# A change to a kernel

A Trainium2 kernel in Tile. Each change is traced through the code before it is run; then its result is given, and at the end why.

## The inputs

From the reference program:

~~~python
D_MODEL = 1024
BATCH = 1
SEQ = 1024
DEPTH = 1
GRID_W = 64
CTX_LEN = 256
HEAD_DIM = 128
N_Q_HEADS = 8
N_KV_HEADS = 2
Q_PER_KV = N_Q_HEADS // N_KV_HEADS
Q_BLOCK = 128
ROPE_THETA = 10000.0
GLA_HEADS = 4
GLA_DK = D_MODEL // (2 * GLA_HEADS)
GLA_DV = D_MODEL // GLA_HEADS
GLA_GATE_RANK = 16
GLA_GATE_NORM = 16.0
GLA_CHUNK = 64
D_FF = 4 * D_MODEL
EPS = 1e-6
IN_SIZES = (
    N_KV_HEADS * HEAD_DIM,
    N_KV_HEADS * HEAD_DIM,
    GLA_HEADS * GLA_DK,
    GLA_HEADS * GLA_DV,
    GLA_GATE_RANK,
    GLA_GATE_RANK,
    N_Q_HEADS * HEAD_DIM,
    GLA_HEADS * GLA_DK,
    GLA_HEADS * GLA_DV,
    D_MODEL,
    D_MODEL,
)
N_CTX_GROUPS = 6
D_IN = int(sum(IN_SIZES))
IN_OFFSETS = tuple(int(o) for o in np.cumsum(IN_SIZES)[:-1])
CTX_COLS = int(sum(IN_SIZES[:N_CTX_GROUPS]))
kernel_name = 'hybrid_gqa_gla_dit_layer'
_drawn_inputs = setup_inputs
def setup_inputs(seed: int = 0) -> dict:
    key = jax.random.key(seed)
    ks = jax.random.split(key, 24)
    f32 = jnp.float32
    def nrm(k, shape, scale=1.0):
        return jax.random.normal(k, shape, f32) * scale
    L, D = DEPTH, D_MODEL
    return {
        'x': nrm(ks[0], (BATCH, SEQ, D)),
        'c': nrm(ks[1], (BATCH, D)),
        'ctx': nrm(ks[2], (BATCH, CTX_LEN, D)),
        'c_ctx': nrm(ks[3], (D,)),
        'w_ada': nrm(ks[4], (L, D, 6 * D), 0.5 * D ** -0.5),
        'b_ada': nrm(ks[5], (L, 6 * D), 0.02),
        'norm1': 1.0 + nrm(ks[6], (L, D), 0.02),
        'w_in': nrm(ks[7], (L, D, D_IN), D ** -0.5),
        'q_norm': 1.0 + nrm(ks[8], (L, HEAD_DIM), 0.02),
        'k_norm': 1.0 + nrm(ks[9], (L, HEAD_DIM), 0.02),
        'w_gk_fwd': nrm(ks[10], (L, GLA_GATE_RANK, GLA_HEADS * GLA_DK), GLA_GATE_RANK ** -0.5),
        'b_gk_fwd': nrm(ks[11], (L, GLA_HEADS * GLA_DK), 0.1),
        'w_gk_bwd': nrm(ks[12], (L, GLA_GATE_RANK, GLA_HEADS * GLA_DK), GLA_GATE_RANK ** -0.5),
        'b_gk_bwd': nrm(ks[13], (L, GLA_HEADS * GLA_DK), 0.1),
        'gla_norm': 1.0 + nrm(ks[14], (L, GLA_DV), 0.02),
        'w_br_attn': nrm(ks[15], (L, N_Q_HEADS * HEAD_DIM, D), (N_Q_HEADS * HEAD_DIM) ** -0.5),
        'w_br_gla': nrm(ks[16], (L, GLA_HEADS * GLA_DV, D), (GLA_HEADS * GLA_DV) ** -0.5),
        'w_out': nrm(ks[17], (L, D, D), D ** -0.5),
        'norm2': 1.0 + nrm(ks[18], (L, D), 0.02),
        'w_mlp1': nrm(ks[19], (L, D, D_FF), D ** -0.5),
        'w_mlp2': nrm(ks[20], (L, D_FF, D), D_FF ** -0.5),
    }
def setup_inputs(seed=0):
    import zlib
    import numpy as np
    out = dict(_drawn_inputs(seed))
    spreads = {}
    factors = {'ctx': 5.289,
     'c_ctx': 4.573,
     'norm1': 8.0,
     'q_norm': 32.884,
     'k_norm': 29.904,
     'w_gk_fwd': 3.789,
     'b_gk_fwd': 8.0,
     'w_gk_bwd': 4.127,
     'b_gk_bwd': 8.0,
     'gla_norm': 21.574,
     'norm2': 17.989}
    for name, (base, spread) in spreads.items():
        noise = np.random.default_rng([zlib.crc32(name.encode()), seed]).standard_normal(out[name].shape)
        drawn = base * np.exp(spread * noise) if base else spread * noise
        out[name] = jnp.asarray(drawn.astype(out[name].dtype))
    for name, factor in factors.items():
        out[name] = (out[name] * factor).astype(out[name].dtype)
    return out
~~~

## The kernel

This version passes the check below. Parts that the changes do not touch are left out, as marked.

~~~python
from contextlib import ExitStack
import concourse.bass as bass
import concourse.tile as tile
from concourse import mybir
from concourse.masks import make_identity
F32 = mybir.dt.float32
F32R = mybir.dt.float32r
I32 = mybir.dt.int32
U8 = mybir.dt.uint8
AF = mybir.ActivationFunctionType
ALU = mybir.AluOpType
AX = mybir.AxisListType
PSUM = bass.MemoryType.PSUM
DRAM = bass.MemoryType.DRAM
P = 128
T = 1024
TC = 256
D = 1024
KT = D // P
NT = T // P
HD = 128
DFF = 4096
EPS = 1e-6
# ... lines 24 to 32 stand in the diff
def merge(main, filler, n_main):
    tot = sum(n for n, _ in filler)
    done_m = done_f = 0
    alive = True
    for n, g in filler:
        for _ in g():
            done_f += 1
            while alive and done_m * tot < done_f * n_main:
                try:
                    next(main)
# ... lines 43 to 45 left out
    run_all(main)
def along(filler, extra, n):
    def g():
        for i, _ in enumerate(filler[1]()):
            if i < n:
                next(extra, None)
            yield
    return filler[0], g
class Layer:
    def __init__(self, ctx, tc, a, out, dbg=None):
        self.ctx, self.tc, self.nc, self.a, self.out = ctx, tc, tc.nc, a, out
# ... lines 57 to 63 stand in the diff
        self.n += 1
        return f"{s}_{self.n}"
    def S(self, dt=F32, shape=(P, 1024)):
        return self.sp.tile(list(shape), dt, tag="S", name=self.nm("S"), bufs=NS)
    def G(self, dt=F32, shape=(P, 1024)):
        return self.sp.tile(list(shape), dt, tag="G", name=self.nm("G"), bufs=NG)
    def t(self, tag, shape, dt=F32, bufs=2):
        return self.sp.tile(list(shape), dt, tag=tag, name=self.nm(tag), bufs=bufs)
    def m1(self, dt=F32, shape=(P, 256)):
        return self.t("m1", shape, dt, bufs=10)
    def ty(self):
        return self.t("ty", (P, 16), bufs=14)
    def m2(self, dt=F32, shape=(P, 512)):
        return self.t("m2", shape, dt, bufs=6)
    def ps(self, tag, shape=(P, 512)):
        tag = self.ptag.get(tag, tag)
        return self.pp.tile(list(shape), F32, tag=tag, name=self.nm(tag), bufs=self.pbufs[tag])
    def psum_phase(self, name, bufs):
        self.pbufs = bufs
        self.ptag = {}
        return self.tc.tile_pool(name=name, bufs=1, space=PSUM)
# ... lines 85 to 87 left out
    def move(self, dst, src):
        self.nc.sync.dma_start(dst.bitcast(F32), src.bitcast(F32))
    def rsqrt(self, x, n):
        nc = self.nc
        y = self.ty()
        u = self.ty()
        y, u = y[:, :n], u[:, :n]
        yi = y.bitcast(I32)
        nc.vector.tensor_scalar(yi, x.bitcast(I32), 1, None, op0=ALU.logical_shift_right)
        nc.vector.tensor_scalar(yi, yi, -1, 0x5F3759DF, op0=ALU.mult, op1=ALU.add)
        for _ in range(5):
            nc.vector.tensor_tensor(u, y, y, op=ALU.mult)
            nc.vector.scalar_tensor_tensor(u, u, -0.5, x, op0=ALU.mult, op1=ALU.mult)
            nc.vector.scalar_tensor_tensor(y, u, 1.5, y, op0=ALU.add, op1=ALU.mult)
        return y
    def load_w(self, *srcs):
        w, load = self.begin_w(*srcs)
        for i in range(2):
            load(i)
        return w
    def begin_w(self, *srcs):
        nc = self.nc
        na, nb = srcs[0].shape[1], sum(x.shape[2] for x in srcs)
        hi = self.t("whi", (P, na, nb), F32R)
        lo = self.t("wlo", (P, na, nb), F32R)
        def load(i):
            s = slice(i * na // 2, (i + 1) * na // 2)
            raw = self.t("wraw", (P, na // 2, nb), bufs=2)
            b = 0
            for x in srcs:
                nc.sync.dma_start(raw[:, :, b:b + x.shape[2]], x[:, s, :])
                b += x.shape[2]
            nc.scalar.copy(hi[:, s, :], raw)
            self.lo_engine.tensor_tensor(lo[:, s, :], raw, hi[:, s, :].bitcast(F32), op=ALU.subtract)
        return (hi, lo), load
    def w_in_cols(self, *c0):
        n = 256 // len(c0)
# ... lines 125 to 135 stand in the diff
            self.mm3(out, w[0][:, k, c0:c0 + P], w[1][:, k, c0:c0 + P], ah, al, k == 0, k == len(acts) - 1)
    def tm(self, w, acts, out):
        for k, (ah, al) in enumerate(acts):
            self.mm3(out, ah, al, w[0][:, k, :], w[1][:, k, :], k == 0, k == len(acts) - 1)
    def hilo(self, hi, lo, src):
        self.nc.scalar.copy(hi, src)
        self.nc.vector.tensor_tensor(lo, src, hi.bitcast(F32), op=ALU.subtract)
    def hx(self, t0, n):
        return [(h[:, t0:t0 + n], l[:, t0:t0 + n]) for h, l in self.hxT]
    def hc(self, t0, n):
        return [(self.hcT[0][k // 4][:, k % 4, t0:t0 + n], self.hcT[1][k // 4][:, k % 4, t0:t0 + n]) for k in range(KT)]
    def constants(self):
        nc, cp = self.nc, self.cp
        self.vec = cp.tile([P, NV], F32, name="vec")
        nc.sync.dma_start(self.vec, self.a["vecs"])
        self.ident = cp.tile([P, P], F32, name="ident")
        make_identity(nc, self.ident)
        self.ones = cp.tile([P, P], F32, name="ones")
        nc.vector.memset(self.ones, 1.0)
        self.reset = cp.tile([P, T], U8, name="reset")
        nc.vector.memset(self.reset, 1)
        nc.vector.memset(self.reset.rearrange("p (c t) -> p c t", t=P)[:, :, 0:1], 0)
    def prologue(self):
        nc, a, vec = self.nc, self.a, self.vec
# ... lines 160 to 164 left out
        w_ada = a["w_ada"].rearrange("r (j c) -> r j c", c=D)
# ... lines 166 to 173 left out
        sc = vec[:, V_C:V_C + 16]
        th = self.cp.tile([P, 16], F32, name="th")
        nc.scalar.activation(th, sc, AF.Tanh, scale=0.5)
        nc.vector.tensor_scalar(th, th, 0.5, 0.5, op0=ALU.mult, op1=ALU.add)
# ... lines 178 to 182 left out
        ssq = self.S()
        for k in range(KT):
            if k == 0:
                nc.scalar.activation(ssq, xt[0], AF.Square)
            else:
                sq = self.S()
                nc.scalar.activation(sq, xt[k], AF.Square)
                nc.vector.tensor_tensor(ssq, ssq, sq, op=ALU.add)
        rs, after = self.token_rstd(ssq)
# ... lines 192 to 233 left out
        with self.tc.issue_after(after.ins):
            rb, after = self.on_all(rs)
# ... lines 236 to 246 left out
        def product(k, j):
            w, c, t = (w0, w1)[j // 4], (j // 2 % 2) * P, j % 2 * 512
            h, l = self.hxT[k]
            self.mm3(p[j], w[0][:, k, c:c + P], w[1][:, k, c:c + P], h[:, t:t + 512], l[:, t:t + 512], k == 0, k == KT - 1)
# ... lines 251 to 266 left out
        cn, sink = self.context_norm(), self.gate_sink(0, 0)
# ... lines 268 to 284 left out
    def token_rstd(self, ssq):
        nc = self.nc
        n = ssq.shape[1] // P
        pss = self.ps("a")
        for i in range(n):
            after = nc.tensor.matmul(pss[:, i:i + 1], ssq[:, i * P:(i + 1) * P], self.ones[:, 0:1], start=True, stop=True)
        ms = self.ty()[:, :n]
        nc.vector.tensor_scalar(ms, pss[:, :n], 1.0 / D, EPS, op0=ALU.mult, op1=ALU.add)
        return self.rsqrt(ms, n), after
    def on_all(self, rs):
        nc = self.nc
        rb = []
        for i in range(rs.shape[1]):
            if i % 4 == 0:
                rb.append(self.ps("a"))
            after = nc.tensor.transpose(rb[-1][:, (i % 4) * P:(i % 4 + 1) * P], rs[:, i:i + 1].broadcast_to([P, P]), self.ident)
        return rb, after
# ... lines 302 to 314 left out
        rs, _ = self.token_rstd(ssc)
        rb, _ = self.on_all(rs)
# ... lines 317 to 326 left out
        raw = self.m1(shape=(P, 2, P))
# ... lines 328 to 331 left out
        hi, lo = self.m1(F32R, (P, 2, P)), self.m1(F32R, (P, 2, P))
        nc.scalar.copy(hi, raw)
        nc.gpsimd.tensor_tensor(lo, raw, hi.bitcast(F32), op=ALU.subtract)
# ... lines 335 to 337 left out
        raw = self.m1(shape=(P, KT, 32))
# ... lines 339 to 371 left out
        for s, _ in todo:
# ... lines 373 to 433 left out
        sq = self.m2(shape=(P, 4, HD))
        nc.scalar.activation(sq, kx, AF.Square)
        ss = self.ty()[:, :4]
        nc.vector.tensor_reduce(ss, sq, axis=AX.X, op=ALU.add)
# ... lines 438 to 460 left out
        for cb in range(2):
            yield from self.fm_block(w, cb, sink)
    def fm_block(self, w, cb, sink):
        for th in range(2):
# ... lines 465 to 501 left out
        def sink(cb, th, p):
            if th == 0:
                s[0] = self.S()
            v = s[0][:, th * 512:(th + 1) * 512]
            self.nc.scalar.activation(v, p, AF.Tanh, scale=0.5)
            if th == 1:
                self.nc.gpsimd.tensor_scalar(s[0], s[0], 0.5, 0.5, op0=ALU.mult, op1=ALU.add)
                self.nc.sync.dma_start(self.sg[which][2 * c + cb], s[0])
# ... lines 510 to 519 left out
        A, Ab = self.G(), self.m1(shape=(P, NT, 32))
# ... lines 521 to 612 left out
        ss = self.ty()[:, :NT]
# ... lines 614 to 640 left out
    def proj_go(self, h):
        nc = self.nc
        def g():
# ... lines 644 to 646 left out
            def finish():
# ... lines 648 to 652 left out
                for f in range(2):
                    if tp % 2 == 0:
                        gt[f] = (self.m2(F32R), self.m2(F32R))
                    hi, lo = (x[:, (tp % 2) * 256:(tp % 2 + 1) * 256] for x in gt[f])
                    src = pt[:, f * 256:(f + 1) * 256]
# ... lines 658 to 662 left out
            def sink(tp, p):
                if pend:
                    finish()
                th = self.m2(shape=(P, 2, 256))
                pv = p.rearrange("p (a d) -> p a d", d=256)
                nc.scalar.activation(th, pv, AF.Tanh, scale=0.5)
                nc.vector.scalar_tensor_tensor(th, th, 1.0, pv, op0=ALU.add, op1=ALU.mult)
                for i in range(2):
                    c = 2 * tp + i
                    nc.vector.scalar_tensor_tensor(th[:, i, :], o[c // 4][:, c % 4, :], r[:, c:c + 1], th[:, i, :], op0=ALU.mult, op1=ALU.mult)
                pend.append((tp, th))
# ... lines 674 to 677 left out
    def proj_v(self):
        def g():
            vx = [(self.G(F32R, (P, 4, 256)), self.G(F32R, (P, 4, 256))) for _ in range(2)]
            def sink(tp, p):
                hi, lo = (x[:, 2 * (tp % 2):2 * (tp % 2) + 2, :] for x in vx[tp // 2])
                self.hilo(hi, lo, p.rearrange("p (a d) -> p a d", d=256))
                if tp % 2:
                    for j in range(2):
                        self.move(self.vD[tp // 2][j], vx[tp // 2][j])
            yield from self.proj_tm(C_AV, sink)
        return (8, g)
    def rope_tables(self):
        nc, a = self.nc, self.a
        cs = [self.G(shape=(P, NT, HD)) for _ in range(2)]
# ... lines 692 to 703 left out
    def proj_qk(self, c0, rt, done):
# ... lines 705 to 710 left out
        def tail():
            ss = self.ty()
            y = []
            for i in range(2):
                sq = self.G(shape=(P, 8, HD))
# ... lines 716 to 720 left out
            for i in range(2):
                xh = x[i].rearrange("p a (h d) -> p (a h) d", d=HD)
# ... lines 723 to 736 left out
            for h in range(2):
                hi, lo = self.G(F32R), self.G(F32R)
# ... lines 739 to 746 left out
    def proj_k(self):
        def done(h, hi, lo):
            for j, t in enumerate((hi, lo)):
                self.move(self.kD[j][h], t)
        return self.proj_qk(C_AK, self.rt[1], done)
    def proj_q(self, c):
        def done(h, hi, lo):
            for j, t in enumerate((hi, lo)):
                self.move(self.qT[j][2 * c + h], t)
        return self.proj_qk(C_AQ + c * 256, self.rt[0], done)
    def in_projection(self):
        nc = self.nc
        with self.psum_phase("pin", {"g": 4, "a": 4}) as self.pp:
            self.lo_engine = nc.gpsimd
            self.gk, self.gq, self.gv, self.o, self.orstd, self.wg = {}, {}, {}, {}, {}, {}
            w1, sink = self.prologue()
# ... lines 763 to 782 left out
    def kv_load(self, kv):
        new = self.S if kv else self.G
        K = [new(F32R), new(F32R)]
        V = [new(F32R, (P, NT, HD)), new(F32R, (P, NT, HD))]
        for j in range(2):
            self.move(K[j], self.kD[j][kv])
        for j in range(2):
            for i in range(2):
                self.move(V[j][:, 4 * i:4 * i + 4, :], self.vD[i][j][:, :, kv * HD:(kv + 1) * HD])
        return K, V
    def q_load(self, kv, qb):
        q = [self.m2(F32R, (P, 4, P)) for _ in range(2)]
        for j in range(2):
            self.move(q[j], self.qT[j][4 * kv:4 * kv + 4, :, qb * P:(qb + 1) * P].rearrange("h d t -> d h t"))
        return q
    def attention_loads(self):
        self.q0 = self.q_load(0, 0)
        self.kvs = [self.kv_load(0), None]
        self.kc, self.vc = self.S(F32R, (P, 2, 512)), self.S(F32R, (P, 2, 512))
        self.move(self.kc, self.kcD)
        self.move(self.vc, self.vcD)
    def attention(self, tail, gate):
        nc = self.nc
        with self.psum_phase("pat", {"s": 2, "sc": 1, "b": 3}) as self.pp:
# ... lines 807 to 813 stand in the diff
                st["sum"] = self.ty()[:, :8].rearrange("p (h s) -> p h s", s=2)
                st["P"] = []
                nb = self.ty()[:, :4]
                mx = self.ty()[:, :12]
                for h in range(4):
                    main, cx = smain[h % 2], scx[:, (h % 2) * 256:(h % 2 + 1) * 256]
                    for o in (0, 512):
                        d = main[:, o:o + 512]
                        self.mm3(d, q[0][:, h, :], q[1][:, h, :], K[0][:, o:o + 512], K[1][:, o:o + 512], True, True)
                        nc.vector.tensor_reduce(mx[:, 3 * h + o // 512:3 * h + o // 512 + 1], d, axis=AX.X, op=ALU.max)
                        yield
                    d = cx
                    self.mm3(d, q[0][:, h, :], q[1][:, h, :], kc[:, 0, kv * TC:(kv + 1) * TC], kc[:, 1, kv * TC:(kv + 1) * TC], True, True)
                    nc.vector.tensor_reduce(mx[:, 3 * h + 2:3 * h + 3], d, axis=AX.X, op=ALU.max)
                    nc.vector.tensor_reduce(nb[:, h:h + 1], mx[:, 3 * h:3 * h + 3], axis=AX.X, op=ALU.max, negate=True)
                    st["todo"].append((h, nb, main, cx))
                    yield
            def exponentials(st):
                h, nb, main, cx = st["todo"].pop(0)
                pm, pc = self.G(), self.m1()
# ... lines 834 to 836 left out
            def transposed(st, kt):
                pt = self.ps("b")
                for h, (pm, pc) in enumerate(st["P"]):
                    src = pm[:, kt * P:(kt + 1) * P] if kt < NT else pc[:, (kt - NT) * P:(kt - NT + 1) * P]
# ... lines 841 to 844 left out
            def reciprocals(st):
                r = self.ty()[:, :4]
                nc.vector.tensor_tensor(r, st["sum"][:, :, 0], st["sum"][:, :, 1], op=ALU.add)
                nc.vector.reciprocal(r, r)
                pt = self.ps("b")
                for h in range(4):
                    nc.tensor.transpose(pt[:, h * P:(h + 1) * P], r[:, h:h + 1].broadcast_to([P, P]), self.ident)
                st["r"] = self.m2()
                nc.scalar.copy(st["r"], pt)
            def values(kv, qb, st, kt):
                if kt == 0:
                    st["pv"] = self.ps("b")
                V = st["V"]
                if kt < NT:
                    vh, vl = V[0][:, kt, :], V[1][:, kt, :]
                else:
                    vh, vl = (vc4[:, j, kt - NT, kv * HD:(kv + 1) * HD] for j in range(2))
                pT = st.pop(kt)
                self.mm3(st["pv"], vh, vl, pT[:, 0, :], pT[:, 1, :], kt == 0, kt == NT + 1)
                if kt < NT + 1:
                    return
# ... lines 866 to 879 stand in the diff
                kv, qb = blocks[n]
                return {"todo": [], "K": kvs[kv][0], "V": kvs[kv][1], "q": self.q_load(kv, qb) if n else self.q0}
            st = start(0)
            def first():
                for _ in scores(0, st):
                    if st["todo"]:
                        exponentials(st)
                    next(tail, None)
                    yield
                run_all(tail)
            self.lo_engine = nc.vector
            merge(first(), [gate], 12)
            self.lo_engine = nc.gpsimd
            late = []
            for n, (kv, qb) in enumerate(blocks):
                nxt, sg = None, iter(())
                if n == 4:
                    kvs[1] = self.kv_load(1)
                if n + 1 < len(blocks):
                    nxt = start(n + 1)
                    sg = scores(blocks[n + 1][0], nxt)
                done = 0
# ... lines 902 to 917 left out
    def modulation(self):
        nc, a = self.nc, self.a
        for v in range(4):
            accs = []
            for j in range(4):
                c0 = (2 + v) * D + j * 256
                acc = self.m1()
                for i in range(4):
                    raw = self.m2(shape=(P, 2, 256))
                    nc.sync.dma_start(raw, a["w_ada"][i * 256:(i + 1) * 256, c0:c0 + 256].rearrange("(k p) c -> p k c", p=P))
                    for k in range(2):
                        sk = self.silu[:, 2 * i + k, 0:1]
                        if i == 0 and k == 0:
                            nc.vector.tensor_scalar(acc, raw[:, k, :], sk, None, op0=ALU.mult)
                        else:
                            nc.vector.scalar_tensor_tensor(acc, raw[:, k, :], sk, acc, op0=ALU.mult, op1=ALU.add)
                accs.append(acc)
                yield
            yield
            p = self.ps("a")[:, :256]
            for j in range(4):
                nc.tensor.matmul(p[32 * j:32 * j + 32, :], self.ones[:, 0:32], accs[j], start=True, stop=True, tile_position=(0, 32 * j))
            row = self.m1()
# ... lines 941 to 1109 stand in the diff
        self.glaT = [d("gla_hi", [KT, P, T], F32R), d("gla_lo", [KT, P, T], F32R)]
        self.modD = d("mod", [4, D], F32)
        self.kcD, self.vcD = d("kc", [P, 2, 512], F32R), d("vc", [P, 2, 512], F32R)
# ... lines 1113 to 1118 stand in the diff
        self.lmask = cp.tile([P, 5, 32], U8, name="lmask")
        lm = self.m1(shape=(P, 5, 32))
        nc.sync.dma_start(lm, a["lmask"])
        nc.gpsimd.tensor_copy(self.lmask, lm)
        self.ident2 = cp.tile([P, 32], F32, name="ident2")
        nc.sync.dma_start(self.ident2, a["ident2"])
        self.gnh = cp.tile([P, 2], F32, name="gnh")
        nc.vector.tensor_scalar(self.gnh, self.vec[:, V_GN:V_GN + 2], 0.5, None, op0=ALU.mult)
        self.gq_b = cp.tile([P, HD], F32, name="gq_b")
        self.gk_b = cp.tile([P, HD], F32, name="gk_b")
        nc.gpsimd.dma_start(self.gq_b, a["q_norm"].broadcast_to([P, HD]))
        nc.gpsimd.dma_start(self.gk_b, a["k_norm"].broadcast_to([P, HD]))
        nc.gpsimd.tensor_scalar(self.gq_b, self.gq_b, HD ** -0.5, None, op0=ALU.mult)
# ... lines 1132 to 1140 stand in the diff
_INS = ['x', 'c', 'ctx', 'c_ctx', 'w_ada', 'b_ada', 'norm1', 'w_in', 'q_norm', 'k_norm', 'w_gk_fwd', 'b_gk_fwd', 'w_gk_bwd', 'b_gk_bwd',
        'gla_norm', 'w_br_attn', 'w_br_gla', 'w_out', 'norm2', 'w_mlp1', 'w_mlp2']
def host_arrays(inputs):
    import numpy as np
# ... lines 1145 to 1156 stand in the diff
    cos, sin = np.cos(ang), np.sin(ang)
    arr['rope_cos'] = np.stack([cos, cos], axis=2).reshape(T, HD)
    arr['rope_sin'] = np.stack([-sin, sin], axis=2).reshape(T, HD)
    r, s = np.arange(P)[:, None] % 32, np.arange(32)
    arr['lmask'] = np.stack([(r // (2 * m) == s // (2 * m)) & (r // m != s // m) for m in LEVELS[:5]], axis=1).astype(np.float32)
    arr['ident2'] = (2.0 * (r == s)).astype(np.float32)
    return {n: np.ascontiguousarray(v) for n, v in arr.items()}
def kernel(**inputs):
    import numpy as np
    import concourse.bacc as bacc
    from concourse.bass_utils import run_bass_kernel_spmd
# ... lines 1168 to 1175 stand in the diff
~~~

## The check

Each version is built for the chip and then run in the instruction-level simulator with its race detector on. The run must end, and the outputs must be finite and agree with the reference within bounds. A version can fail by a data race, a semaphore race, a deadlock, NaN or inf, wrong values, a read of memory that it has not written, or a refusal by the build. The simulator fills memory that was never written with NaN and refuses most reads of bytes that still belong to an earlier tile. Tile gives a tile its slot at its first write; tiles of one tag take their slots in the order in which the code first writes them, while other ready work may be reordered; a deadlock over slots is found when the kernel is built.

## Change 1, to the kernel above

~~~diff
--- before.py
+++ after.py
@@ -24,9 +24,10 @@
 C_AK, C_AV, C_GK, C_GV, C_LR = 0, 256, 512, 1024, 2048
 C_AQ, C_GQ, C_GO, C_GA, C_GG = 2080, 3104, 3616, 4640, 5664
 LEVELS = (16, 8, 4, 2, 1, 64, 32)
-V_C, V_CC, V_SH1, V_SC1, V_N1, V_N2, V_SH2, V_SC2, V_BF, V_BB, V_GN = 0, 8, 16, 24, 32, 40, 48, 56, 64, 68, 72
-NV = 74
+V_C, V_CC, V_SH1, V_SC1, V_N1, V_N2, V_SH2, V_SC2, V_BF, V_BB, V_GN, V_GT = 0, 8, 16, 24, 32, 40, 48, 56, 64, 68, 72, 74
+NV = 90
 NS, NG = 19, 16
+NU, NW, NM = 31, 8, 9
 def run_all(g):
     for _ in g:
         pass
@@ -57,7 +58,6 @@
         self.dbg = dbg or {}
         e = ctx.enter_context
         self.cp = e(tc.tile_pool(name="cp", bufs=1))
-        self.sp = e(tc.tile_pool(name="sp", bufs=2))
         self.dp = e(tc.tile_pool(name="dp", bufs=1, space=DRAM))
         self.n = 0
     def nm(self, s):
@@ -125,11 +125,11 @@
         return [self.a["w_in"][:, c:c + n].rearrange("(k p) c -> p k c", p=P) for c in c0]
     def w_in_chunk(self, *c0):
         return self.load_w(*self.w_in_cols(*c0))
-    def mm3(self, out, lh, ll, rh, rl, first, last):
-        nc = self.nc
-        nc.tensor.matmul(out, lh, rh, start=first, stop=False)
-        nc.tensor.matmul(out, lh, rl, start=False, stop=False)
-        nc.tensor.matmul(out, ll, rh, start=False, stop=last)
+    def mm3(self, out, lh, ll, rh, rl, first, last, more=False):
+        nc = self.nc
+        nc.tensor.matmul(out, lh, rh, start=first, stop=False, skip_group_check=more)
+        nc.tensor.matmul(out, lh, rl, start=False, stop=False, skip_group_check=more)
+        nc.tensor.matmul(out, ll, rh, start=False, stop=last, skip_group_check=more)
     def fm(self, w, c0, acts, out, ks=range(KT)):
         for k in ks:
             ah, al = acts[k]
@@ -807,7 +807,6 @@
             self.ptag = {"g": "b", "a": "b"}
             smain, scx = [self.ps("s", (P, 1024)) for _ in range(2)], self.ps("sc")
             kc, vc = self.kc, self.vc
-            self.at = [[None, None] for _ in range(4)]
             vc4 = vc.rearrange("p j (t d) -> p j t d", d=256)
             def scores(kv, st):
                 K, q = st["K"], st["q"]
@@ -866,14 +865,10 @@
                 rb = st["r"]
                 nc.vector.tensor_tensor(rb, st["pv"], rb, op=ALU.mult)
                 rv = rb.rearrange("p (h t) -> p h t", t=P)
-                th, t0 = qb // 4, (qb % 4) * P
-                for i in range(2):
-                    hp = 2 * kv + i
-                    if qb % 4 == 0:
-                        new = self.G if kv and th else self.S
-                        self.at[hp][th] = (new(F32R, (P, 2, 512)), new(F32R, (P, 2, 512)))
-                    hi, lo = (x[:, :, t0:t0 + P] for x in self.at[hp][th])
-                    self.hilo(hi, lo, rv[:, 2 * i:2 * i + 2, :])
+                at = self.S(F32R, (P, 2, 4, P))
+                self.hilo(at[:, 0], at[:, 1], rv)
+                for j in range(2):
+                    self.move(self.atT[j][4 * kv:4 * kv + 4, :, qb * P:(qb + 1) * P].rearrange("h d t -> d h t"), at[:, j])
             blocks = [(kv, qb) for kv in range(2) for qb in range(NT)]
             kvs = self.kvs
             def start(n):
@@ -941,169 +936,249 @@
             nc.scalar.copy(row, p)
             nc.sync.dma_start(self.modD[v].rearrange("(j c) -> j c", j=4), row[0:P:32, :])
             yield
-    def hl(self, tag):
-        return (self.S if tag == "S" else self.G)(F32R, (P, 2, 512))
-    def w_rows(self, name, c0):
-        return self.load_w(self.a[name][:, c0:c0 + 256].rearrange("(k p) c -> p k c", p=P))
+    def U(self, dt=F32R, shape=(P, 2, 512)):
+        return self.t("U", shape, dt, bufs=NU)
+    def m(self, dt=F32, shape=(P, 512)):
+        return self.t("m", shape, dt, bufs=NM)
+    def raw_weights(self, src):
+        raw = self.t("R", src.shape, bufs=2)
+        self.nc.sync.dma_start(raw, src)
+        return raw
+    def split(self, v, engine=None):
+        w = self.t("W", (P, 2, 512), F32R, bufs=NW)
+        hi, lo = w[:, 0, :], w[:, 1, :]
+        if len(v.shape) == 3:
+            hi, lo = (x.rearrange("p (a b) -> p a b", b=v.shape[2]) for x in (hi, lo))
+        elif len(v.shape) == 4:
+            hi, lo = (x.rearrange("p (a b c) -> p a b c", b=v.shape[2], c=v.shape[3]) for x in (hi, lo))
+        self.nc.scalar.copy(hi, v)
+        (engine or self.nc.vector).tensor_tensor(lo, v, hi.bitcast(F32), op=ALU.subtract)
+        return w
+    def wcols(self, name, c0):
+        return self.a[name][:, c0:c0 + 256].rearrange("(k p) c -> p k c", p=P)
+    def product(self, out, w, x, n, first, last, at=lambda j: j * P, more=True):
+        for j in range(n):
+            c = at(j)
+            xh, xl = x(j)
+            self.mm3(out, w[:, 0, c:c + P], w[:, 1, c:c + P], xh, xl, first and j == 0, last and j == n - 1, more and not first)
+    def plain(self, name, c, x, sink):
+        raw = self.raw_weights(self.wcols(name, c * 256))
+        w = [[self.split(raw[:, 4 * h:4 * h + 4, s * P:(s + 1) * P]) for h in range(2)] for s in range(2)]
+        for s, th in ((0, 0), (1, 0), (0, 1), (1, 1)):
+            p = self.ps("g")
+            for h in range(2):
+                self.product(p, w[s][h], lambda j: x(4 * h + j, th), 4, h == 0, h == 1, more=False)
+            sink(2 * c + s, th, p)
+    def operand(self, src):
+        x = []
+        for k in range(KT):
+            t = [self.U(F32R, (P, T)) for _ in range(2)]
+            for j in range(2):
+                self.move(t[j], src[j][k])
+            x.append(t)
+        return lambda k, th: tuple(v[:, th * 512:(th + 1) * 512] for v in x[k])
     def merge_branches(self):
         nc = self.nc
-        yA = []
+        self.y = y = [None] * KT
+        gl = self.operand(self.glaT)
+        def first(b, th, p):
+            if th == 0 and y[b] is None:
+                y[b] = self.U(F32, (P, T))
+                nc.sync.dma_start(y[b], self.sg[1][b])
+            v = y[b][:, th * 512:(th + 1) * 512]
+            nc.vector.tensor_tensor(v, v, p, op=ALU.mult)
         for c in range(4):
-            w = self.w_rows("w_br_attn", c * 256)
-            for cb in range(2):
-                g = self.G()
-                nc.sync.dma_start(g, self.sg[0][2 * c + cb])
-                for th in range(2):
-                    p = self.ps("g")
-                    self.fm(w, cb * P, [(self.at[h // 2][th][0][:, h % 2, :], self.at[h // 2][th][1][:, h % 2, :]) for h in range(8)], p)
-                    v = g[:, th * 512:(th + 1) * 512]
-                    nc.vector.tensor_tensor(v, v, p, op=ALU.mult)
-                yA.append(g)
-        gl = []
-        for k in range(KT):
-            t = [self.G(F32R), self.G(F32R)] if k == 4 else [self.S(F32R), self.S(F32R)]
-            for j in range(2):
-                self.move(t[j], self.glaT[j][k])
-            gl.append(t)
-        self.y = [[None, None] for _ in range(KT)]
-        n = 0
+            self.plain("w_br_gla", c, gl, first)
+        at = self.operand(self.atT)
+        g = {}
+        def second(b, th, p):
+            s = slice(th * 512, (th + 1) * 512)
+            if th == 0:
+                g[b] = self.U(F32, (P, T))
+                nc.sync.dma_start(g[b], self.sg[0][b])
+            v = g[b][:, s]
+            nc.vector.tensor_tensor(v, v, p, op=ALU.mult)
+            nc.vector.tensor_tensor(y[b][:, s], y[b][:, s], v, op=ALU.add)
         for c in range(4):
-            w = self.w_rows("w_br_gla", c * 256)
-            for cb in range(2):
-                b = 2 * c + cb
-                g = self.S()
-                nc.sync.dma_start(g, self.sg[1][b])
-                for th in range(2):
-                    s = slice(th * 512, (th + 1) * 512)
-                    p = self.ps("g")
-                    self.fm(w, cb * P, [(h[:, s], l[:, s]) for h, l in gl], p)
-                    nc.vector.tensor_tensor(g[:, s], g[:, s], p, op=ALU.mult)
-                    nc.vector.tensor_tensor(g[:, s], g[:, s], yA[b][:, s], op=ALU.add)
-                    y = self.hl("S" if n < 3 else "G")
-                    n += 1
-                    self.hilo(y[:, 0, :], y[:, 1, :], g[:, s])
-                    self.y[b][th] = y
+            self.plain("w_br_attn", c, at, second)
     def load_mod(self):
         nc, vec = self.nc, self.vec
-        self.gt = [self.S(), None]
-        nc.sync.dma_start(self.gt[0], self.modD[0:1, :].broadcast_to([P, D]))
-        for i in range(2):
-            bt = self.m2()
-            nc.sync.dma_start(bt, self.a["b_gt"][0:1, i * 512:(i + 1) * 512].broadcast_to([P, 512]))
-            v = self.gt[0][:, i * 512:(i + 1) * 512]
-            nc.gpsimd.tensor_tensor(v, v, bt, op=ALU.add)
-        self.ab2 = self.cp.tile([P, 2, KT], F32, name="ab2")
-        sh, sc = self.ab2[:, 1, :], self.ab2[:, 0, :]
-        nc.sync.dma_start(sh, self.modD[1].rearrange("(k p) -> p k", p=P))
-        nc.sync.dma_start(sc, self.modD[2].rearrange("(k p) -> p k", p=P))
-        nc.vector.tensor_tensor(sh, sh, vec[:, V_SH2:V_SH2 + 8], op=ALU.add)
-        nc.vector.tensor_tensor(sc, sc, vec[:, V_SC2:V_SC2 + 8], op=ALU.add)
-        nc.vector.scalar_tensor_tensor(sc, sc, 1.0, vec[:, V_N2:V_N2 + 8], op0=ALU.add, op1=ALU.mult)
-    def load_gt2(self):
-        nc = self.nc
-        self.gt[1] = self.S()
-        nc.sync.dma_start(self.gt[1], self.modD[3:4, :].broadcast_to([P, D]))
-        for i in range(2):
-            bt = self.m2()
-            nc.sync.dma_start(bt, self.a["b_gt"][1:2, i * 512:(i + 1) * 512].broadcast_to([P, 512]))
-            v = self.gt[1][:, i * 512:(i + 1) * 512]
-            nc.gpsimd.tensor_tensor(v, v, bt, op=ALU.add)
+        self.mc = mc = self.cp.tile([P, 4, KT], F32, name="mc")
+        for v in range(4):
+            nc.sync.dma_start(mc[:, v, :], self.modD[v].rearrange("(k p) -> p k", p=P))
+        for v, o in ((0, V_GT), (1, V_SH2), (2, V_SC2), (3, V_GT + 8)):
+            nc.vector.tensor_tensor(mc[:, v, :], mc[:, v, :], vec[:, o:o + 8], op=ALU.add)
+        nc.vector.scalar_tensor_tensor(mc[:, 2, :], mc[:, 2, :], 1.0, vec[:, V_N2:V_N2 + 8], op0=ALU.add, op1=ALU.mult)
     def out_projection(self):
-        nc = self.nc
-        self.load_mod()
-        self.x1 = []
-        for t in range(NT):
-            x = self.G() if t < 3 else self.S()
-            nc.sync.dma_start(x, self.a["x"][t * P:(t + 1) * P, :])
-            self.x1.append(x)
-        self.h2 = [[None, None] for _ in range(KT)]
+        nc, mc = self.nc, self.mc
+        yh = {}
+        for k in range(KT):
+            for th in range(2):
+                yh[k, th] = self.U()
+                self.hilo(yh[k, th][:, 0, :], yh[k, th][:, 1, :], self.y[k][:, th * 512:(th + 1) * 512])
+        x = [None] * KT
+        ssq = [self.m(), self.m()]
+        self.B = [[None] * 4 for _ in range(7)]
+        def sink(b, th, p):
+            if x[b] is None:
+                x[b] = self.U(F32, (P, T))
+                nc.sync.dma_start(x[b], self.a["xT"][b * P:(b + 1) * P, :])
+            s = slice(th * 512, (th + 1) * 512)
+            v = x[b][:, s]
+            nc.vector.scalar_tensor_tensor(v, p, mc[:, 0, b:b + 1], v, op0=ALU.mult, op1=ALU.add)
+            nc.sync.dma_start(self.xD[b, :, s], v)
+            if b == 0:
+                nc.scalar.activation(ssq[th], v, AF.Square)
+            else:
+                sq = self.m()
+                nc.scalar.activation(sq, v, AF.Square)
+                nc.vector.tensor_tensor(ssq[th], ssq[th], sq, op=ALU.add)
+            if b == KT - 1:
+                self.norm2(th, ssq[th], x)
         for c in range(4):
-            w = self.w_rows("w_out", c * 256)
-            cs = slice(c * 256, (c + 1) * 256)
-            for t in range(NT):
-                th, t0 = t // 4, (t % 4) * P
-                p = self.ps("g")[:, :256]
-                self.tm(w, [(self.y[k][th][:, 0, t0:t0 + P], self.y[k][th][:, 1, t0:t0 + P]) for k in range(KT)], p)
-                u = self.m1()
-                nc.vector.tensor_tensor(u, p, self.gt[0][:, cs], op=ALU.mult)
-                nc.vector.tensor_tensor(self.x1[t][:, cs], self.x1[t][:, cs], u, op=ALU.add)
-                if c == 3:
-                    if t % 4 == 0:
-                        ss = self.ty()[:, :8].rearrange("p (t s) -> p t s", s=2)
-                    for i in range(2):
-                        z = self.m2()
-                        nc.scalar.activation(z, self.x1[t][:, i * 512:(i + 1) * 512], AF.Square, accum_out=ss[:, t % 4, i:i + 1])
-                    if t % 4 == 3:
-                        self.norm2(th, ss)
-        self.load_gt2()
-    def norm2(self, th, ss):
-        nc = self.nc
-        ms = self.ty()[:, :4]
-        nc.vector.tensor_tensor(ms, ss[:, :, 0], ss[:, :, 1], op=ALU.add)
-        nc.vector.tensor_scalar(ms, ms, 1.0 / D, EPS, op0=ALU.mult, op1=ALU.add)
-        r = self.rsqrt(ms, 4)
-        p = self.ps("a")
-        for i in range(4):
-            nc.tensor.transpose(p[:, i * P:(i + 1) * P], r[:, i:i + 1].broadcast_to([P, P]), self.ident)
-        rb = self.m2()
-        nc.scalar.copy(rb, p)
-        for k in range(KT):
-            p = self.ps("a")
-            for i in range(4):
-                nc.tensor.transpose(p[:, i * P:(i + 1) * P], self.x1[4 * th + i][:, k * P:(k + 1) * P], self.ident)
-            z = self.m2()
-            nc.vector.tensor_tensor(z, p, rb, op=ALU.mult)
-            nc.scalar.activation(z, z, AF.Identity, scale=self.ab2[:, 0, k:k + 1], bias=self.ab2[:, 1, k:k + 1])
-            h = self.hl("S" if th == 0 or k < 2 else "G")
-            self.hilo(h[:, 0, :], h[:, 1, :], z)
-            self.h2[k][th] = h
-    def mlp1(self, b):
-        nc = self.nc
-        w = self.w_rows("w_mlp1", b * 256)
-        u = [[None, None], [None, None]]
-        for th in range(2):
-            for cb in range(2):
-                p = self.ps("g")
-                self.fm(w, cb * P, [(self.h2[k][th][:, 0, :], self.h2[k][th][:, 1, :]) for k in range(KT)], p)
-                r = self.m2()
-                nc.scalar.activation(r, p, AF.Relu)
-                t = self.hl("S" if cb == th == 0 else "G")
-                nc.scalar.activation(t[:, 0, :], r, AF.Square)
-                nc.vector.tensor_tensor(r, r, r, op=ALU.mult)
-                nc.vector.tensor_tensor(t[:, 1, :], r, t[:, 0, :].bitcast(F32), op=ALU.subtract)
-                u[cb][th] = t
-        return u
-    def mlp2_weights(self, b):
-        nc = self.nc
-        hi = self.t("whi", (P, 2, 1024), F32R)
-        lo = self.t("wlo", (P, 2, 1024), F32R)
-        for i in range(2):
-            raw = self.t("wraw", (P, 1024), bufs=2)
-            nc.sync.dma_start(raw, self.a["w_mlp2"][b * 256 + i * P:b * 256 + (i + 1) * P, :])
-            nc.gpsimd.tensor_tensor(raw, raw, self.gt[1], op=ALU.mult)
-            nc.scalar.copy(hi[:, i, :], raw)
-            nc.gpsimd.tensor_tensor(lo[:, i, :], raw, hi[:, i, :].bitcast(F32), op=ALU.subtract)
-        return hi, lo
-    def mlp2(self, w, u, last):
-        nc = self.nc
-        for t in range(NT):
-            th, t0 = t // 4, (t % 4) * P
-            for nh in range(2):
-                s = slice(nh * 512, (nh + 1) * 512)
-                p = self.ps("g")
-                for k in range(2):
-                    self.mm3(p, u[k][th][:, 0, t0:t0 + P], u[k][th][:, 1, t0:t0 + P], w[0][:, k, s], w[1][:, k, s], k == 0, k == 1)
-                nc.vector.tensor_tensor(self.x1[t][:, s], self.x1[t][:, s], p, op=ALU.add)
-                if last:
-                    nc.sync.dma_start(self.out[t * P:(t + 1) * P, s], self.x1[t][:, s])
+            self.plain("w_out", c, lambda k, th: (yh[k, th][:, 0, :], yh[k, th][:, 1, :]), sink)
+    def block(self, i, j, v):
+        b = self.U()
+        self.hilo(b[:, 0, :], b[:, 1, :], v)
+        self.B[i][j] = b
+    def norm2(self, th, ssq, x):
+        nc, mc = self.nc, self.mc
+        rs, _ = self.token_rstd(ssq)
+        rp, _ = self.on_all(rs)
+        rb = self.m()
+        nc.scalar.copy(rb, rp[0])
+        z = [t[:, th * 512:(th + 1) * 512] for t in x]
+        for k in (0, 2, 4, 6, 1, 3, 5, 7):
+            nc.vector.tensor_tensor(z[k], z[k], rb, op=ALU.mult)
+            nc.vector.tensor_scalar(z[k], z[k], mc[:, 2, k:k + 1], mc[:, 1, k:k + 1], op0=ALU.mult, op1=ALU.add)
+            if th == 0:
+                self.block(k % 2, k // 2, z[k])
+        if th == 0:
+            return
+        op = lambda a, b, o: self.plus(a, b, o)
+        z0 = [t[:, 0:512] for t in x]
+        t1 = [op(z[2 * j], z0[2 * j], ALU.subtract) for j in range(4)]
+        for j in range(4):
+            self.block(4, j, t1[j])
+        t2 = []
+        for j in range(4):
+            t2.append(op(z[2 * j + 1], t1[j], ALU.subtract))
+            self.block(5, j, t2[j])
+        for j in range(4):
+            self.block(2, j, z[2 * j + 1])
+        for j in range(4):
+            self.block(6, j, op(z[2 * j + 1], z[2 * j], ALU.subtract))
+        for j in range(4):
+            self.block(3, j, op(z0[2 * j + 1], t2[j], ALU.subtract))
+    def plus(self, a, b, o, engine=None):
+        r = self.m()
+        (engine or self.nc.vector).tensor_tensor(r, a, b, op=o)
+        return r
+    ORDER = (0, 1, 5, 4, 6, 2, 3)
+    def sums(self, blk):
+        nc = self.nc
+        a11, a12, a21, a22 = blk(0, 0), blk(1, 0), blk(0, 1), blk(1, 1)
+        q = self.t("Q", (P, 4, 512), bufs=1)
+        s = [q[:, i, :].rearrange("p (a b) -> p a b", b=a11.shape[2]) if len(a11.shape) == 3 else
+             q[:, i, :].rearrange("p (a b c) -> p a b c", b=a11.shape[2], c=a11.shape[3]) for i in range(4)]
+        tt = nc.gpsimd.tensor_tensor
+        tt(s[0], a21, a22, op=ALU.add)
+        tt(s[1], s[0], a11, op=ALU.subtract)
+        tt(s[2], a11, a21, op=ALU.subtract)
+        tt(s[3], a12, s[1], op=ALU.subtract)
+        return (a11, a12, s[3], a22, s[0], s[1], s[2])
+    def mlp1_unit(self, u):
+        nc = self.nc
+        raw = self.raw_weights(self.wcols("w_mlp1", u * 256))
+        blk = lambda kh, s: raw[:, kh::2, s * P:(s + 1) * P]
+        A = blk(0, 0), blk(1, 0)
+        bank = [self.ps("g") for _ in range(3)]
+        of = (0, 1, 2, 0, 2, 0, 0)
+        keep, out = {}, {}
+        def done(n, z):
+            r = self.m()
+            nc.scalar.activation(r, z, AF.Relu)
+            out[n] = self.m()
+            nc.scalar.activation(out[n], r, AF.Square)
+        def store(i, v):
+            nc.sync.dma_start(self.uD[u, i], v)
+        def copied(p):
+            r = self.m()
+            nc.scalar.copy(r, p)
+            return r
+        for i in self.ORDER:
+            if i == 5:
+                A = self.sums(blk)
+            w = self.split(A[i])
+            p = bank[of[i]]
+            self.product(p, w, lambda j: (self.B[i][j][:, 0, :], self.B[i][j][:, 1, :]), 4, i in (0, 1, 4), True)
+            if i == 0:
+                keep[11] = copied(p)
+            elif i == 1:
+                done(11, self.plus(keep[11], p, ALU.add))
+                store(0, out[11])
+            elif i == 5:
+                keep[12] = copied(p)
+            elif i == 4:
+                keep[22] = copied(p)
+            elif i == 6:
+                done(22, self.plus(keep[22], p, ALU.add))
+                store(2, out[22])
+            elif i == 2:
+                done(12, self.plus(keep[12], p, ALU.add))
+                t1 = self.plus(out[12], out[11], ALU.subtract)
+                store(4, t1)
+                t2 = self.plus(out[22], t1, ALU.subtract)
+                store(5, t2)
+                store(6, self.plus(out[22], out[12], ALU.subtract))
+            else:
+                done(21, p)
+                store(1, out[21])
+                store(3, self.plus(out[21], t2, ALU.subtract))
+            yield
+    def mlp2_chunk(self, n, x):
+        nc = self.nc
+        ub = {}
+        def load(i):
+            raw = self.U(F32, (P, 2, 512))
+            nc.sync.dma_start(raw, self.uD[2 * n:2 * n + 2, i].rearrange("j p t -> p j t"))
+            hi, lo = self.U(), self.U()
+            nc.scalar.copy(hi, raw)
+            (nc.gpsimd if i in (2, 3, 6) else nc.vector).tensor_tensor(lo, raw, hi.bitcast(F32), op=ALU.subtract)
+            ub[i] = hi, lo
+        of = (0, 1, 2, 0, 2, 0, 0)
+        to = {0: (0, 0), 1: (0, 0), 5: (0, 1), 4: (1, 1), 6: (1, 1), 2: (0, 1), 3: (1, 0)}
+        for q in range(2):
+            raw = self.raw_weights(self.a["w_mlp2"][n * 512:(n + 1) * 512, q * 512:(q + 1) * 512].rearrange("(k p) c -> p k c", p=P))
+            v = raw.rearrange("p k (r s c) -> p k r s c", r=2, s=2)
+            A = self.sums(lambda kh, s: v[:, kh::2, :, s, :])
+            bank = [[self.ps("g") for _ in range(3)] for _ in range(2)]
+            for i in self.ORDER:
+                if q == 0:
+                    load(i)
+                w = self.split(A[i])
+                for r in range(2):
+                    p = bank[r][of[i]]
+                    self.product(p, w, lambda j: (ub[i][0][:, j, :], ub[i][1][:, j, :]), 2, i in (0, 1, 4), True, lambda j: (2 * j + r) * P)
+                    s, th = to[i]
+                    b = 4 * q + 2 * r + s
+                    d = x[b][:, th * 512:(th + 1) * 512]
+                    nc.vector.scalar_tensor_tensor(d, p, self.mc[:, 3, b:b + 1], d, op0=ALU.mult, op1=ALU.add)
+                    if n == 7 and i in (1, 6, 2, 3):
+                        nc.sync.dma_start(self.out[b * P:(b + 1) * P, th * 512:(th + 1) * 512], d)
     def mlp(self):
-        nb = DFF // 256
-        u = self.mlp1(0)
-        for b in range(nb):
-            un = self.mlp1(b + 1) if b + 1 < nb else None
-            w2 = self.mlp2_weights(b)
-            self.mlp2(w2, u, b == nb - 1)
-            u = un
+        nc = self.nc
+        units = [self.mlp1_unit(u) for u in range(16)]
+        for u in (0, 0, 1, 1):
+            next(units[u])
+        for g in units:
+            run_all(g)
+        x = []
+        for b in range(KT):
+            x.append(self.U(F32, (P, T)))
+            nc.sync.dma_start(x[b], self.xD[b])
+        for n in range(8):
+            self.mlp2_chunk(n, x)
     def dram_scratch(self):
         d = lambda n, s, dt: self.dp.tile(s, dt, name=n)
         self.sg = [d("sga", [KT, P, T], F32), d("sgg", [KT, P, T], F32)]
@@ -1113,6 +1188,9 @@
         self.S0 = [d("s0f", [4, P, 256], F32), d("s0b", [4, P, 256], F32)]
         self.vD = [[d(f"v{i}{j}", [P, 4, 256], F32R) for j in "hl"] for i in range(2)]
         self.kD = [d("k_hi", [2, P, T], F32R), d("k_lo", [2, P, T], F32R)]
+        self.atT = [d("at_hi", [8, P, T], F32R), d("at_lo", [8, P, T], F32R)]
+        self.xD = d("x1", [KT, P, T], F32)
+        self.uD = d("u", [16, 7, P, 512], F32)
         self.qT = [d("q_hi", [8, P, T], F32R), d("q_lo", [8, P, T], F32R)]
     def small_constants(self):
         nc, cp, a = self.nc, self.cp, self.a
@@ -1132,9 +1210,11 @@
     def build(self):
         self.constants()
         self.dram_scratch()
-        self.small_constants()
-        self.attention(*self.in_projection())
-        with self.psum_phase("pout", {"g": 5, "a": 3}) as self.pp:
+        with self.tc.tile_pool(name="sp", bufs=2) as self.sp:
+            self.small_constants()
+            self.attention(*self.in_projection())
+        with self.tc.tile_pool(name="tl", bufs=2, reuse_waits="tile") as self.sp, self.psum_phase("pout", {"g": 6, "a": 2}) as self.pp:
+            self.load_mod()
             self.merge_branches()
             self.out_projection()
             self.mlp()
@@ -1145,12 +1225,11 @@
     i = {n: np.asarray(inputs[n]) for n in _INS}
     cols = lambda v: v.reshape(-1, P).T
     b = i['b_ada'][0]
-    arr = {n: i[n][0] for n in ('x', 'w_ada', 'w_in', 'q_norm', 'k_norm', 'w_gk_fwd', 'w_gk_bwd', 'w_br_attn', 'w_br_gla', 'w_out', 'w_mlp1', 'w_mlp2')}
+    arr = {n: i[n][0] for n in ('w_ada', 'w_in', 'q_norm', 'k_norm', 'w_gk_fwd', 'w_gk_bwd', 'w_br_attn', 'w_br_gla', 'w_out', 'w_mlp1', 'w_mlp2')}
     arr['q_norm'], arr['k_norm'] = i['q_norm'], i['k_norm']
     arr['xT'], arr['ctxT'] = i['x'][0].T, i['ctx'][0].T
     arr['vecs'] = np.concatenate([cols(i['c'][0]), cols(i['c_ctx']), cols(b[:1024]), cols(b[1024:2048]), cols(i['norm1'][0]), cols(i['norm2'][0]),
-                                  cols(b[3072:4096]), cols(b[4096:5120]), cols(i['b_gk_fwd'][0]), cols(i['b_gk_bwd'][0]), cols(i['gla_norm'][0])], axis=1)
-    arr['b_gt'] = np.stack([b[2048:3072], b[5120:6144]])
+                                  cols(b[3072:4096]), cols(b[4096:5120]), cols(i['b_gk_fwd'][0]), cols(i['b_gk_bwd'][0]), cols(i['gla_norm'][0]), cols(b[2048:3072]), cols(b[5120:6144])], axis=1)
     freqs = (10000.0 ** (-np.arange(0, 64, 2) / 64.0)).astype(np.float32)
     t = np.arange(T)
     ang = np.stack([(t // 64).astype(np.float32)[:, None] * freqs, (t % 64).astype(np.float32)[:, None] * freqs], axis=1)
@@ -1168,8 +1247,8 @@
     nc = bacc.Bacc("TRN2", target_bir_lowering=False, num_devices=1)
     arr = host_arrays(inputs)
     a = {n: nc.dram_tensor(f"in_{n}_dram", v.shape, mybir.dt.from_np(v.dtype), kind="ExternalInput").ap() for n, v in arr.items()}
-    out = nc.dram_tensor("out_0_dram", (T, D), F32, kind="ExternalOutput").ap()
+    out = nc.dram_tensor("out_0_dram", (D, T), F32, kind="ExternalOutput").ap()
     with tile.TileContext(nc) as tc, ExitStack() as ctx:
         Layer(ctx, tc, a, out).build()
     r = run_bass_kernel_spmd(nc, [{f"in_{n}_dram": v for n, v in arr.items()}], core_ids=[0])
-    return r.results[0]["out_0_dram"].reshape(1, T, D)
+    return np.ascontiguousarray(r.results[0]["out_0_dram"].T).reshape(1, T, D)
~~~

### Trace

1. The diff, in order.
- Constants: `V_GT = 74`, `NV` 74 to 90, `NU, NW, NM = 31, 8, 9`.
- `self.sp` leaves `__init__`; `build` now opens pool "sp" and then pool "tl".
- `mm3` gains `more`, passed as `skip_group_check`.
- Attention: `self.at` goes; one S tile per block is split and moved to DRAM `atT`.
- The tail gets tags U, m, R, W, Q; `plain`, `operand`, `merge_branches`, `load_mod`, `out_projection` and `norm2` are rewritten feature-major.
- `mlp1_unit` and `mlp2_chunk` use seven block products over three g banks (in `mlp2_chunk` three for each `r`) and DRAM `uD`; DRAM `xD` goes from `out_projection` to `mlp`.
- Host: `x` and `b_gt` go, `vecs` gains 16 columns, the output is (D, T) and is transposed on the host.

2. Constants and host. The old columns end at 74. The two appended `cols` fill 74..81 (b[2048:3072]) and 82..89 (b[5120:6144]). `modD[v]` holds chunk 2+v: gate, shift2, scale2, gate2. `load_mod` adds V_GT, V_SH2, V_SC2, V_GT+8, which match. `mc` is written by four DMAs before the vector adds. `xT` was already a host array. The removed `x` and `b_gt` had their printed readers in the removed code.

3. Attention store. `at` is (P,2,4,P); `at[:, 0]` is (P,4,P), as is `rv`. The target `atT[j][4*kv:4*kv+4, :, qb*P:...]` holds head 4kv+h, the old `at[h//2][th][..][:, h%2]` order. Are S slots short? Before, a group of four q blocks held four S tiles to the end; now one tile per block lives until its DMA ends, so demand falls. The DRAM tile is tracked between this write and `operand`'s read.

4. Space. Tail in bytes per partition: U 31×4096 = 126976, m 9×2048 = 18432, R 2×8192 = 16384, W 8×4096 = 32768, Q 8192, ty 14×64 = 896; sum 203648. Old sp from printed tags: S 77824, G 65536, whi and wlo 32768, wraw 8192, m1 10240, m2 12288, ty 896; sum 207744. The tail is 4096 below it. The constants grow by 64 (vec) and by 64 (`mc` over `ab2`), and the old pool passed with them. Sp only loses demand. PSUM is 6+2 = 8 banks.

5. Pool change. Does a tail read need an sp tile? `glaT`, `atT`, `sg` and `modD` are DRAM; `vec`, `ident`, `ones`, `mc` are in cp. None does. New writes over old sp bytes are ordered by Tile's pool reuse, here with `reuse_waits="tile"`; its inner working is not shown.

6. U slots, merge. `gl` takes 16, `y` takes 8: 24. The first 7 `at` tiles fit at once, and the other 9 wait for `gl` tiles, whose last readers are earlier matmuls. The last gla `y` writes come before the at loads in code. Then 8+16+2 `g` = 26. `yh` 16 beside `y` 8 = 24, as the at tiles drain.

7. U slots, `out_projection`. `yh` 16 and `x` 8 give 24. At sink(7,0), `norm2(0)` writes 8 B tiles. Is 32 reached? For c=3 the order is (0,0),(1,0),(0,1),(1,1), so both th=0 products precede sink(7,0) and `yh[k,0]` are free: 8+8+8 = 24. At `norm2(1)` all `yh` are done: x 8 + B 8 = 16; B4 20, B5 24, B2 28. B6 would make 32 if x stayed. But `op(z[2j+1], z[2j])` is the last read of x[2j] (its `z0` half was read in t1), so each even x tile frees just before its B6 tile: at most 29 counted conservatively. The B3 round frees each odd x through `z0[2j+1]`. The end is 28, within 31.

8. m slots. `norm2(1)`: t1 four, t2 four, at most 8 while t2 is built; t1 tiles then end and the later temporaries are single. `mlp1_unit`: at i=6 of unit 0 live are both `out[11]`, keep12, keep22, z, r, out22 = 7. At i=2: both `out[11]`, out22, keep12, z, r, out12 = 7. At i=3: t2, r, out21, one difference, the other unit's out[11] = 5. Nine suffice.

9. Other slots. R: units 0 and 1 hold two; unit 2 starts after both are emitted in full. Q's one buffer is last read by the split at i=2, before the next `sums`. W: four per `plain` call, eight slots. g: two interleaved units use 3+3, and `mlp2_chunk` uses 2×3. In mlp2, x 8 + 14 hi/lo + 1 raw = 23; the next chunk's tiles wait on earlier products only.

10. Algebra. A is (a11, a12, S4, a22, S1, S2, S3). B0=B11, B1=B21, B2=B22, B4=T1=B12-B11, B5=T2=B22-T1, B6=B22-B12, B3=B21-T2. With `of = (0,1,2,0,2,0,0)`: bank 0 gets P0, is copied, then +P5 (keep12), +P6 and +P3. Bank 1 is P1. Bank 2 is P4 (keep22), then +P2. C11 = P0+P1; C22 = P0+P5+P6+P4; C12 = (P0+P5)+(P4+P2); C21 = P0+P5+P6+P3, where P3 = -A22(T2-B21). All four are Winograd's forms.

11. Accumulation after a read. Starts occur only for i in (0,1,4), j=0. For i=5, start is False on bank 0 with its bits set. The Trainium skill's PSUM page says such a matmul adds, and that a synchronised mid-group read is allowed; the same-tile dependency orders the read against the next matmul. Each of the products that start (i = 0, 1, 4) has its own bank, so no other start clears these bits.

12. Indices. mlp1: `raw[:, kh::2, ...]` index j is k=2j+kh; `block(k % 2, k // 2)` agrees. mlp2: `uD[2n+j, i]` has unit row block s as k=4n+2j+s, matching `kh::2`. Weight column (2j+r)*P is the flattened (a b c); output b=4q+2r+s is the column r*256+s*128. `to` adds P0,P1 to (0,0); bank 0 after P5, then bank 2 after P2, to (0,1); P4, then bank 0 after P6, to (1,1); bank 0 after P3 to (1,0). Stores at i in 1, 6, 2, 3 are each block's last add; n=7 covers q 0 and 1, all eight b.

13. In-place x. `xD[b,:,s]` is stored before `norm2` overwrites v; Tile sees the DMA read and the later vector write. The reload therefore holds the unnormalised residual.

14. Operands. Gpsimd touches only SBUF (`sums`, lo parts). Vector ops take one PSUM input each. Views have at most three free dimensions. The lambdas over h, th, i, r run inside their iteration.

15. Forecast. No fault was found. The riskiest access is the B6/B3 round against 31 U slots, closed by `op(z[2 * j + 1], z[2 * j], ALU.subtract)` being the last read of x[2j]. What remains is the extra rounding of the block sums, with hi/lo splits retained, and the handling of `reuse_waits` and `skip_group_check`. A pass is expected.

Verdict before the run: it passes the check (chance of passing: 83 in 100).

### Result

The version passed the check. It also gave the right result on a Trainium2 chip.

## Why change 1 passed

A near version deadlocked:

~~~text
DeadlockException: Deadlock detected!
Tile R_2008_14451 (needed by I-14452, InstDMACopy from kernel.py::945) is waiting for a slot of tag 'R' of pool 'tl' (bufs=2); all of that tag's slots are held by R_1948_14135, R_1950_14142.
Tile Q_1951_14144 (needed by I-14145, InstTensorTensor from kernel.py::1085) is waiting for a slot of tag 'Q' of pool 'tl' (bufs=1); all of that tag's slots are held by Q_1949_14137.
[cut]
~~~

From that version to this one (the hunks that bear on the fault; 3 others are left out):

~~~diff
--- before.py
+++ after.py
@@ -1091,6 +1091,6 @@
         nc = self.nc
         raw = self.raw_weights(self.wcols("w_mlp1", u * 256))
-        A = self.sums(lambda kh, s: raw[:, kh::2, s * P:(s + 1) * P])
-        yield
+        blk = lambda kh, s: raw[:, kh::2, s * P:(s + 1) * P]
+        A = blk(0, 0), blk(1, 0)
         bank = [self.ps("g") for _ in range(3)]
         of = (0, 1, 2, 0, 2, 0, 0)
@@ -1108,4 +1108,6 @@
             return r
         for i in self.ORDER:
+            if i == 5:
+                A = self.sums(blk)
             w = self.split(A[i])
             p = bank[of[i]]
@@ -1168,9 +1170,6 @@
         nc = self.nc
         units = [self.mlp1_unit(u) for u in range(16)]
-        for u in (0, 1):
+        for u in (0, 0, 1, 1):
             next(units[u])
-        for _ in range(7):
-            for u in (0, 1):
-                next(units[u], None)
         for g in units:
             run_all(g)
~~~

The easiest place to break is tag `Q`, `bufs=1`, while units 0 and 1 are interleaved. `sums` fills one Q tile. In `ORDER` its parts are read by the splits at i = 5, 4, 6 and 2, so the slot frees only after the split at i = 2.

Here `for u in (0, 0, 1, 1)` advances each unit through i = 0 and 1, which need only `A = blk(0, 0), blk(1, 0)`, views of `raw`. `if i == 5: A = self.sums(blk)` delays Q. `run_all(g)` then emits all of unit 0's remaining splits before unit 1's `sums`.

The near version called `sums` before the first `yield`, so both units asked for Q at once. The message shows Q_1951_14144 waiting while Q_1949_14137 holds the only slot, and R_2008_14451 waiting on the two R tiles, R_1948_14135 and R_1950_14142, likely those of units 0 and 1. Its alternating rounds placed unit 1's W tile for i = 5 ahead of unit 0's for i = 4. Tiles of one tag are first written in code order. Likely cycle: that W tile needs Q_1951, Q_1951 needs unit 0's later splits, and those wait behind it in tag W. The cut message does not print the W link. The slot-order rule comes from the stated check; the Q and R waits come from the message.

The trace in hindsight. The forecast was right. Step 9 decided it: Q is last read at i=2, before the next `sums`. It did not quote the advance order `(0, 0, 1, 1)` that makes this so, and step 15 ranked the U slots above it.

Step 3, "held four S tiles": false for the last group, where `self.G if kv and th` took G; the old total was 12 S and 4 G tiles. Step 4, "the old pool passed with them": false; it passed with constants 128 bytes smaller (64 in `vec`, 64 for `mc` over `ab2`).

Step 4's sp sum rests on printed tags only. Step 5 left `reuse_waits` and step 15 `skip_group_check` open; the pass settles both for this kernel, and the chip result confirms the values.

To carry over. When generators are interleaved over a single-buffer tag, list the tile's last reader in each generator and check that it is emitted before the next generator's first write, counting the code order of the other tags they share.
